# A change to a kernel

A Trainium2 kernel in raw Bass. Each change is traced through the code before it is run; then its result is given, and at the end why.

## The inputs

From the reference program:

~~~python
D_MODEL = 1024
BATCH = 1
SEQ = 512
DEPTH = 2
HEAD_DIM = 64
PLE_DIM = 256
GRID_W = 64
ROPE_THETA = 10000.0
RMS_EPS = 1e-6
D_FF = 2816
A_HEADS = 12
A_KV_HEADS = 4
A_GROUP = A_HEADS // A_KV_HEADS
A_RADIUS = 128
B_PAIRS = ((128, 1), (512, 4), (2048, 16))
B_SLOTS = 4
B_HEADS = B_SLOTS * len(B_PAIRS)
C_HEADS = D_MODEL // HEAD_DIM
NA_KH = 8
NA_KW = 16
A_Q = A_HEADS * HEAD_DIM
A_KV = A_KV_HEADS * HEAD_DIM
B_W = B_HEADS * HEAD_DIM
AB_IN = A_Q + 2 * A_KV + 3 * B_W
AB_OUT = A_Q + B_SLOTS * HEAD_DIM
C_IN = 3 * C_HEADS * HEAD_DIM
C_OUT = C_HEADS * HEAD_DIM
N_EVEN = (DEPTH + 1) // 2
N_ODD = DEPTH // 2
NEG_INF = -1e30
DEPTH_2 = 1
EPS = 1e-6
D_MIX = D_MODEL
HG_HEADS = 4
HG_DK = 128
HG_DV = 128
HG_WIDTH = HG_HEADS * HG_DV
HG_CHUNK = 64
NSA_HEADS = 8
NSA_KV_GROUPS = 2
NSA_HD = 64
NSA_WIDTH = NSA_HEADS * NSA_HD
NSA_KV = NSA_KV_GROUPS * NSA_HD
CMP_BLOCK = 32
CMP_STRIDE = 16
CMP_HIDDEN = 256
SEL_BLOCK = 64
N_SEL = 16
WINDOW = 512
Q_BLOCK = 128
TOP_K = 8
def setup_inputs(seed=0):
    out = dict(first_inputs(seed))
    for name, value in second_inputs(seed + 1).items():
        if name != "x":
            out[name + "_2"] = value
    return out
def setup_inputs(seed=0):
    import zlib
    import numpy as np
    out = dict(_drawn_inputs(seed))
    spreads = {}
    factors = {'sink_a': 56.32,
     'norm1_g_2': 2.969,
     'hg_norm_g_2': 16.467,
     'cmp_pos_k_2': 8.0,
     'cmp_b1_k_2': 60.97,
     'cmp_pos_v_2': 14.085,
     'cmp_b1_v_2': 64.0,
     'final_g_2': 7.93,
     'norm2_g_2': 4.7,
     'router_bias_2': 3.366}
    for name, (base, spread) in spreads.items():
        noise = np.random.default_rng([zlib.crc32(name.encode()), seed]).standard_normal(out[name].shape)
        drawn = base * np.exp(spread * noise) if base else spread * noise
        out[name] = __import__('jax').numpy.asarray(drawn.astype(out[name].dtype))
    for name, factor in factors.items():
        out[name] = (out[name] * factor).astype(out[name].dtype)
    return out
~~~

## The kernel

This version passes the check below. Parts that the changes do not touch are left out, as marked.

~~~python
from contextlib import ExitStack, contextmanager
import numpy as np
import concourse.bass as bass
from concourse import mybir
ALU = mybir.AluOpType
ACT = mybir.ActivationFunctionType
AX = mybir.AxisListType
F32 = mybir.dt.float32
F32R = mybir.dt.float32r
I32 = mybir.dt.int32
P = 128
T = 512
TT = T // P
D = 1024
# ... lines 15 to 17 left out
HD = 64
# ... lines 19 to 22 left out
N_EXP = 64
EXP_H = 256
TOP_K = 8
MAX_BLOCKS = T * TOP_K // P + N_EXP
MIN_BLOCKS = T * TOP_K // P
NS = 3
SCMAX = 384 + 512 + 512
ROUTED_SCALE = 2.5
HG_SCALE = 128 ** -0.5
N_CMP = (T - 32) // 16 + 1
GELU_C = 2.0 * (2.0 / np.pi) ** 0.5
A_PAIRS = [(0, 3), (1, 4), (2, 5), (6, 9), (7, 10), (8, 11)]
N_PAIRS = [(0, 4), (1, 5), (2, 6), (3, 7)]
# ... lines 36 to 69 left out
        self.eng, self.sem, self.n, self.turn = eng, sem, 0, None
# ... lines 71 to 86 left out
def block_kernel(nc, dr, out, stop_at=None):
    with ExitStack() as ctx:
        def sb(name, n):
            return ctx.enter_context(nc.sbuf_tensor(name, [P, n], F32))
        def sem(name):
            return ctx.enter_context(nc.semaphore(name))
        def tiles(ap, n):
            return ap.rearrange("p (a n) -> p a n", n=n)
# ... lines 95 to 97 left out
        xn_buf = sb("xn_buf", KD * T)
# ... lines 99 to 103 left out
        big = sb("big", 16384)
        s_buf = sb("s_buf", NS * SCMAX)
        pt_buf = sb("pt_buf", 2 * SCMAX)
        assert 2 * NF * T <= 16384 + NS * SCMAX + 2 * SCMAX
        mask = sb("mask", 3072)
        rot = sb("rot", 2 * T)
        eye = sb("eye", P)
# ... lines 111 to 113 left out
        sil_buf = sb("sil_buf", 2 * T)
# ... lines 115 to 118 left out
        small = sb("small", 512)
        cols = sb("cols", NCOL)
        mod = sb("mod", 64)
        ps_t = ctx.enter_context(nc.psum_tensor("ps", [P, 8 * T], F32))
        h, xn, mixed = tiles(h_buf[:, :], T), tiles(xn_buf[:, :], T), tiles(mixed_buf[:, :], T)
# ... lines 124 to 128 left out
        ps = tiles(ps_t[:, :], T)
# ... lines 130 to 139 left out
        def col(name):
            a, n = COLS[name]
            return cols[:, a:a + n]
# ... lines 143 to 161 left out
        ada = {n: sem(f"ada_{n}") for n in ("c", "used", "ps", "read")}
# ... lines 163 to 211 left out
        def plan_c():
# ... lines 213 to 215 left out
            for p in range(8):
                for t in range(TT):
                    lo, b = C_LO[t], 2 * (len(units) % 2)
                    slot = len(units) // 2 % 3
                    units.append(dict(
                        mms=[(b + hf, 0, 256, q[64 * hf:64 * hf + 64, p, t * P:t * P + P], kk[64 * hf:64 * hf + 64, p, lo:lo + 256])
# ... lines 222 to 225 left out
                        chunks=[(hf, c * P, v[:, lo // 64 + 2 * c, (2 * p + hf) * HD:(2 * p + hf + 1) * HD])
                                for c in range(2) for hf in range(2)],
                        pair=p, t=t))
            return units
        R_HQ, R_HF, R_HG = 0, 4 * T, 8 * T
        R_NQ, R_NR, R_KCV, R_KSW = 12 * T, 16 * T, 20 * T, 22 * T
        R_VI = 24 * T
        R_VSW = R_VI + TT * T
# ... lines 234 to 261 stand in the diff
        at = pairs = 0
        copies, owner = {"act": 0, "dve": 0}, []
        def piece(eng):
            copies[eng] += 1
            owner.append((eng, copies[eng]))
            return len(owner) - 1, eng, copies[eng]
        for name, units in (("ab", plan_ab()), ("c", plan_c())):
            for j in range(len(units) + 1):
                if j < len(units):
# ... lines 271 to 273 left out
                    un["pieces"] = [(*piece("dve" if (j % 2 == 1 if n == 4 else k == 1) else "act"), 4 * k, min(4 * k + 4, n))
                                    for k in range((n + 3) // 4)]
                if j > 0 and units[j - 1]["last"]:
                    units[j - 1]["spread"] = piece("act")
# ... lines 278 to 287 stand in the diff
        negm_p, den_p, rden_p = ([small[:, a + 8 * j:a + 8 * j + 8] for j in range(2)] for a in (128, 144, 168))
# ... lines 289 to 300 stand in the diff
        cm = {n: sem(f"cm_{n}") for n in ("blk", "g1", "th", "hid", "kv")}
        rt = {n: sem(f"rt_{n}") for n in ("lg", "sig")}
        moe = {n: sem(f"moe_{n}") for n in ("sil", "hid", "dn", "sh")}
# ... lines 304 to 325 left out
        o_out = [sem(f"o_out{s}") for s in range(2)]
        ROWS = 12
# ... lines 328 to 344 left out
        rows = [big[:, r * D:(r + 1) * D] for r in range(ROWS)]
# ... lines 346 to 349 left out
        before, iota_t = mask[:, 0:P], mask[:, P:P + T]
# ... lines 351 to 370 left out
        def each_unit(eng, phase, part, work=None):
# ... lines 372 to 377 left out
            def turn(i, last):
                for j in range(step):
                    if not last or j + 2 < step:
                        part(phase, i, step, j + 2, floats((j + 2) % step))
                    if work is not None:
                        work(i, j)
# ... lines 384 to 392 left out
        def _(sp):
# ... lines 394 to 424 left out
            def stream_down(phase):
                with sp.Fori(0, KD // 2) as i:
                    for j in range(6):
# ... lines 428 to 430 left out
                        sp.dma_start(stage[j % 2][:, 0:n], dr[phase][bass.ds(2 * i + j // 3, 1), :, a:a + n].rearrange(
                            "a p n -> p (a n)")).then_inc(loaded[j % 2], 16)
                        if phase in ADA_PART and j >= 2:
# ... lines 434 to 443 stand in the diff
                    stream(f"gu_{l}_{k}")
                    stream_down(f"down_{l}_{k}")
                elif st.startswith("ple"):
                    l = st[-1]
                    sp.wait_ge(h_ready, NORM_H[f"ple_{l}"])
                    sp.dma_start(p_buf, dr["pT"][int(l), :, :]).then_inc(p_in, 16)
                    stream(f"pg_{l}")
# ... lines 451 to 457 stand in the diff
                    def bias(n):
                        sp.dma_start(mask[:, n % 3 * D:(n % 3 + 1) * D], dr["rpb"][n, :, :]).then_inc(c_bias_in[n % 3], 16)
                    stream("in_c")
                    sp.wait_ge(h_ready, H_AT["mix_0"])
                    sp.wait_ge(ada["ps"], 12)
# ... lines 463 to 472 left out
                    for n in range(3, 16):
                        sp.wait_ge(fo["sc_read"], 2 * (FOLDED["c"]["at"] + 2 * (n - 2)))
                        bias(n)
                    others("out_c")
                elif st == "mix_2":
                    stream("in_2")
# ... lines 479 to 486 stand in the diff
                    sp.wait_ge(h_ready, H_AT["mix_2"])
                    sp.dma_start(mask[:, 0:709], dr["mask_m"]).then_inc(tab["const_in"], 16)
                    others("shared")
                    sp.wait_ge(tab["tok_sb"], TT)
                    sp.dma_start(dr["tok"].rearrange("(t p) n -> p t n", p=P), tok).then_inc(tab["tok_out"], 16)
# ... lines 492 to 549 left out
        def _(pe):
# ... lines 551 to 643 left out
            def folded(name):
# ... lines 645 to 651 left out
                for i in range(len(units) + 3):
# ... lines 653 to 670 left out
                    if i >= 3:
# ... lines 672 to 682 left out
                            last = nc.tensor.matmul(ps[64 * hf:64 * hf + 64, 6 + un["pair"] % 2, un["t"] * P:un["t"] * P + P], v,
                                                    pt_part[j % 2][:, c * P:c * P + P], start=(c < 2), stop=(c >= nk - 2))
                        last.then_inc(fo["pv"], 1)
                        if un["last"]:
                            k = un["spread"][0]
                            pe.wait_ge(fo["rden"], n + 1)
                            bank_free(k)
                            for t in range(TT):
                                for hf in range(2):
                                    rd = rden_p[un["pair"] % 2][:, 4 * hf + t:4 * hf + t + 1].to_broadcast([P, HD])
                                    last = nc.tensor.matmul(ps[64 * hf:64 * hf + 64, 4 + k % 2, t * P:t * P + P], rd, eye[:, :],
# ... lines 694 to 733 stand in the diff
                def values(i):
                    hd, lv = i // 8, i % 8
                    pe.wait_ge(hg["mul"], i + 1)
                    if lv == 0 and hd >= 2:
                        pe.wait_ge(hg["o_out"], hd - 1)
# ... lines 739 to 775 left out
            def compress():
# ... lines 777 to 791 left out
                for kv in range(2):
                    pe.wait_ge(cm["hid"], kv + 1)
                    w2 = tiles(col("w2k" if kv == 0 else "w2v"), HD)
                    hb = s_buf[:, 2048 + kv * 128:2048 + kv * 128 + 124].rearrange("p (j n) -> p j n", j=2)
# ... lines 796 to 805 stand in the diff
                    for k in range(KD):
                        if t == 0:
# ... lines 808 to 895 left out
                pe.sem_inc(bk["dn"], 1)
# ... lines 897 to 930 left out
            for st in STAGES:
# ... lines 932 to 965 left out
                elif st == "mix_2":
                    norm_sum("first")
                    norm_sum("norm1")
                    dense("in_2", "norm1")
# ... lines 970 to 976 stand in the diff
                    router()
# ... lines 978 to 988 left out
        def _(act):
# ... lines 990 to 1022 left out
            def operand(k, *ready, shift=None):
                act.wait_ge(*ready)
                if shift is None:
                    ins = nc.scalar.activation(x_hi[:, k, :], mixed[:, k, :], ACT.Copy)
                else:
                    ins = nc.scalar.activation(x_hi[:, k, :], mixed[:, k, :], ACT.Identity, bias=shift[:, k:k + 1])
                ins.then_inc(x_hi_ready, 1)
            def ffn(st):
# ... lines 1031 to 1033 left out
                def work(i, j):
# ... lines 1035 to 1038 left out
                    else:
                        act.wait_ge(evac_done, i * 2 + (U + 4))
                        nc.scalar.activation(hid_buf[:, bass.ds(i * T, T)], tmp[:, 0, :], ACT.Copy).then_inc(hid_hi_ready, 1)
                weights(f"gu_{l}_{k}", work)
                if st == "ffn1_0":
                    nc.scalar.activation(mod[:, 56:64], col("c"), ACT.Silu).then_inc(ada["c"], 1)
                weights(f"down_{l}_{k}")
            def folded(name):
# ... lines 1047 to 1052 stand in the diff
                        negm, den = negm_p[un["pair"] % 2], den_p[un["pair"] % 2]
                        for hf in range(2):
                            k = 4 * hf + un["t"]
                            act.wait_ge(fo["sc_read"], 2 * (at + i) + hf + 1)
                            if hf == 0 and un["first"] and n >= 2:
                                act.wait_ge(fo["rden"], n - 1)
                            width = sum(m[2] for m in un["masks"][hf])
                            p = s_part[i % 3][:, 768 * hf:768 * hf + width]
                            nc.scalar.activation(p, p, ACT.Exp, scale=-1.0, bias=negm[:, k:k + 1], accum_out=den[:, k:k + 1]
                                                 ).then_inc(fo["exps"], 1)
                        if un["last"] and un["sinks"] is not None:
                            if un["pair"] > 0:
                                act.wait_ge(fo["rden"], n)
                            for hf in range(2):
                                sink = un["sinks"][hf]
# ... lines 1068 to 1122 stand in the diff
                nc.scalar.activation(z, z, ACT.Sigmoid).then_inc(hg["sig"], 1)
                nc.scalar.activation(big[:, R_HG:R_NQ], big[:, R_HG:R_NQ], ACT.Silu).then_inc(hg["sig"], 1)
                gt = big[:, R_GATE:R_GATE + TT * 24]
# ... lines 1126 to 1159 left out
            for st in STAGES:
# ... lines 1161 to 1191 left out
                elif st == "mix_2":
# ... lines 1193 to 1199 left out
                    nc.scalar.activation(small[:, 64:72], small[:, 64:72], ACT.Exp).then_inc(hg["lbe"], 1)
                    hgrn_gates()
                    for kv in range(2):
                        act.wait_ge(cm["th"], kv + 1)
# ... lines 1204 to 1212 stand in the diff
                elif st == "moe":
                    def h_tokens(t):
                        act.wait_ge(tab["xt_ps"], t + 1)
                        b = 2 + 2 * (t % 2)
                        nc.scalar.activation(x_tok[:, t, :], ps_t[:, b * T:b * T + D], ACT.Copy).then_inc(tab["xt_sb"], 1)
# ... lines 1218 to 1276 left out
                    def evacuate(s, i):
                        act.wait_ge(bk["dn"], i * 2 + (s + 2))
                        act.wait_ge(o_out[s], i * 16 + 16)
                        b = 4 + 2 * s
                        nc.scalar.activation(o_sb[s], ps_t[:, b * T:b * T + D], ACT.Copy).then_inc(bk["oev"], 1)
# ... lines 1282 to 1379 left out
        def _(dve):
# ... lines 1381 to 1402 left out
            def operand(name, shift=None):
                for k in range(KD):
                    dve.wait_ge(x_hi_ready, PART_AT[name] + k + 1)
                    hi = x_hi[:, k, :].bitcast(F32)
                    if shift is None:
                        ins = nc.vector.tensor_tensor(x_lo[:, k, :], mixed[:, k, :], hi, ALU.subtract)
                    else:
                        ins = nc.vector.scalar_tensor_tensor(out=x_lo[:, k, :], in0=mixed[:, k, :], scalar=shift[:, k:k + 1],
                                                             in1=hi, op0=ALU.add, op1=ALU.subtract)
                    ins.then_inc(x_ready, 1)
# ... lines 1413 to 1495 left out
            def folded(name):
# ... lines 1497 to 1500 left out
                    link(nc.vector.tensor_scalar(nsink, col("sink"), -1.0, None, ALU.mult))
                for i in range(len(units) + 5):
# ... lines 1503 to 1545 left out
                    if i >= 5 and units[i - 5]["last"]:
# ... lines 1547 to 1551 left out
                            m = by_column(m)
                        elif un["pair"] >= 6:
# ... lines 1554 to 1615 stand in the diff
                    blk = s_buf[:, kv * 1024:kv * 1024 + 992].rearrange("p (l g c) -> p g c l", l=16, g=2)
                    src = big[:, R_KCV + kv * T:R_KCV + (kv + 1) * T]
                    for g in range(2):
                        for par in range(2):
                            for half in range(2):
                                r = slice(64 * g, 64 * g + 64)
                                tk = src[r, 16 * half:16 * half + 16 * N_CMP].rearrange("p (c m q) -> p c m q", m=8, q=2)
# ... lines 1623 to 1627 left out
            def compress():
# ... lines 1629 to 1641 left out
                for kv in range(2):
                    x1 = s_buf[:, 2048 + kv * 128:2048 + kv * 128 + 124]
                    t3 = s_buf[:, 2304 + kv * 128:2304 + kv * 128 + 124]
# ... lines 1645 to 1654 stand in the diff
                lg = col("lb")
                m = small[:, 72:76]
                link(nc.vector.tensor_tensor(m, lg[:, 0:4], lg[:, 4:8], ALU.max))
                nc.vector.tensor_tensor(lbs[:, 0:4], lg[:, 0:4], m, ALU.subtract)
                nc.vector.tensor_tensor(lbs[:, 4:8], lg[:, 4:8], m, ALU.subtract).then_inc(hg["lbe"], 1)
# ... lines 1660 to 1902 left out
                        nc.vector.tensor_tensor(y, y, rows[n % ROWS], ALU.add).then_inc(fin["row"], 1)
                        dve.wait_ge(fin["row"], n + 1)
                    link(nc.vector.tensor_tensor(y, y, g2_row, ALU.mult))
                    nc.vector.tensor_tensor(y, y, x_tok[:, t, :], ALU.add).then_inc(fin["sum"], 1)
# ... lines 1907 to 1913 left out
            for st in STAGES:
# ... lines 1915 to 1944 left out
                    dve.sem_inc(FOLDED["ab"]["qkv"], 1)
# ... lines 1946 to 1959 left out
                elif st == "mix_2":
# ... lines 1961 to 1973 left out
                    for k in range(4):
                        dve.wait_ge(units_done, U + k + 1)
                        src = ps[:, k % 2, :]
# ... lines 1977 to 1984 left out
                    compress_blocks()
                    hgrn_gates()
# ... lines 1987 to 1996 stand in the diff
                    norm("norm2", xn)
# ... lines 1998 to 2005 left out
def _halves(w):
    n, _, cols = (u := _units(w, 256)).shape
# ... lines 2008 to 2013 left out
    q, kk = np.arange(P)[:, None], np.arange(896)[None, :]
# ... lines 2015 to 2018 left out
    step = 4 * (ki - qi)
    mask_ab = np.concatenate(
        [where(np.abs(near) <= 128)] + [where(np.abs(step + d) <= 64) for d in range(-3, 4)]
        + [where(np.abs(step) <= 256), where((np.abs(step) <= 1024) & (step % 16 == 0))], axis=1)
# ... lines 2023 to 2032 left out
    mask_n = np.concatenate([causal, where(cmp_ok).reshape(P, TT * 32)], axis=1)
    mask_n = np.concatenate([mask_n, (np.arange(P) >= 31).astype(np.float32)[:, None]], axis=1)
# ... lines 2035 to 2037 left out
        half = 64 >> lv
# ... lines 2039 to 2049 left out
    return dict(mask_ab=mask_ab, mask_c=mask_c, mask_n=mask_n, mask_h=mask_h, mask_m=mask_m, rot=rot,
                eye=np.eye(P, dtype=np.float32))
# ... lines 2052 to 2077 left out
    bias = []
# ... lines 2079 to 2084 left out
    hq, hf, hi, hgt, nq, kc, vc, ks, vs, kw, vw, ng = np.split(
        f("w_in_2")[0], np.cumsum([512] * 5 + [128] * 6).tolist(), axis=1)
# ... lines 2087 to 2094 left out
    gu, dn = f("w_exp_gu_2")[0], f("w_exp_dn_2")[0]
# ... lines 2096 to 2113 left out
def _program(nc, arrays, stop_at=None):
    dr = {n: nc.dram_tensor(f"in_{n}", a.shape, F32, kind="ExternalInput").ap() for n, a in arrays.items()}
    dr["tok"] = nc.dram_tensor("tokens", [T, D], F32, kind="Internal").ap()
    dr["slots"] = nc.dram_tensor("slot_rows", [MAX_BLOCKS, P, D], I32, kind="Internal").ap()
    dr["block_e"] = nc.dram_tensor("block_experts", [1, P], I32, kind="Internal").ap()
# ... lines 2119 to 2128 left out
~~~

## The check

Each version is built for the chip and then run in the instruction-level simulator with its race detector on. The run must end, and the outputs must be finite and agree with the reference within bounds. A version can fail by a data race, a semaphore race, a deadlock, NaN or inf, wrong values, a read of memory that it has not written, or a refusal by the build. The simulator fills memory that was never written with NaN and refuses most reads of bytes that still belong to an earlier tile.

## Change 1, to the kernel above

~~~diff
--- before.py
+++ after.py
@@ -234,28 +234,25 @@
         R_GATE = R_VSW + TT * 256
         R_KCMP = R_GATE + TT * 24
         R_VCMP = R_KCMP + 32
+        N_MASK = 1024
         gates = tiles(big[:, R_GATE:R_GATE + TT * 24], 24)
         kcmp = big[:, R_KCMP:R_KCMP + 32]
-        vcmp = tiles(big[:, R_VCMP:R_VCMP + 2 * HD], HD)
+        vcmp = tiles(big[:, R_VCMP:R_VCMP + 8 * HD], HD)
         def plan_n():
             q, qr = tiles(big[:, R_NQ:R_NR], T), tiles(big[:, R_NR:R_KCV], T)
             kk = tiles(big[:, R_KSW:R_VI], T)
             v = tiles(big[:, R_VSW:R_GATE], 256)
+            rows = [slice(64 * hf, 64 * hf + 64) for hf in range(2)]
             units = []
             for p in range(4):
-                for hf in range(2):
-                    r = slice(64 * hf, 64 * hf + 64)
-                    for t in range(TT):
-                        n = (t + 1) * P
-                        segs = [(qr[r, p, t * P:t * P + P], kk[r, 0, 0:n], mask[:, 384 - t * P:512], 0, n),
-                                (qr[r, p, t * P:t * P + P], kk[r, 1, 0:n], mask[:, 384 - t * P:512], n, n),
-                                (q[r, p, t * P:t * P + P], kcmp[r, :], mask[:, 512 + 32 * t:544 + 32 * t], 2 * n, 32)]
-                        chunks = [(g, g * n + c * P, P, v[:, c, g * P + hf * HD:g * P + hf * HD + HD])
-                                  for g in range(2) for c in range(t + 1)]
-                        chunks.append((2, 2 * n, 32, vcmp[0:32, hf, :]))
-                        units.append(dict(segs=segs, groups=[(0, n), (n, n), (2 * n, 32)], sink=None, chunks=chunks,
-                                          gate=3 * N_PAIRS[p][hf], pair=p, out=4 + p, half=hf, t=t,
-                                          last=hf == 1 and t == TT - 1, first=hf == 0 and t == 0))
+                for t in range(TT):
+                    n, tk = (t + 1) * P, slice(t * P, t * P + P)
+                    units.append(dict(
+                        mms=[(2 * g + hf, n, qr[rows[hf], p, tk], kk[rows[hf], g, 0:n]) for g in range(2) for hf in range(2)],
+                        mask=mask[:, N_MASK + 384 - t * P:N_MASK + 512], n=n, pair=p, t=t, first=t == 0, last=t == TT - 1,
+                        chunks=[(hf, T * (2 * g + hf) + c * P, v[:, c, g * P + hf * HD:g * P + hf * HD + HD])
+                                for c in range(t + 1) for g in range(2) for hf in range(2)],
+                        cmp=[(hf, q[rows[hf], p, tk], kcmp[rows[hf], :], (p * TT + t) * 32) for hf in range(2)]))
             return units
         FOLDED = {}
         fo = {n: sem(f"fo_{n}") for n in ("sc_ready", "sc_read", "exps", "pt_ready", "pts_act", "pts_dve", "pv", "out", "es", "rden")}
@@ -278,10 +275,23 @@
             FOLDED[name] = dict(units=units, at=at, pairs=pairs, mask_in=sem(f"{name}_mask_in"), qkv=sem(f"{name}_qkv"))
             at += len(units)
             pairs += units[-1]["pair"] + 1
-        att = {n: sem(f"att_{n}") for n in ("sc_ready", "sc_read", "negm", "exps", "probs", "pt_ready", "pts", "pv", "out")}
-        ATT = {"n": dict(att, units=plan_n(), at=0, pairs=0, mask_in=sem("n_mask_in"), qkv=sem("n_qkv"), sc=(0,), pt=(3,))}
+        att = {n: sem(f"att_{n}") for n in ("mask_in", "qkv", "sc_ready", "sc_read", "exps", "probs", "pt_ready", "pts", "pv", "out",
+                                            "c_ready", "c_less", "c_exp", "c_probs")}
+        n_units, C_AT, turns_n = plan_n(), 3, 0
+        for j, un in enumerate(n_units):
+            un["pieces"] = list(range(turns_n, turns_n + un["t"] + 1))
+            turns_n += un["t"] + 1
+            if j == C_AT:
+                c_pieces = [turns_n, turns_n + 1]
+                turns_n += 2
         es_ready = sem("es_ready")
         spread_at = [un["spread"][0] for f in FOLDED.values() for un in f["units"] if un["last"]]
+        n_s = [xn_buf[:, 0:2048], xn_buf[:, 2048:4096], s_buf[:, 0:2048]]
+        n_pt = [pt_buf[:, 0:2048], s_buf[:, 2048:4096]]
+        n_neg, n_den = ([small[:, a + 4 * j:a + 4 * j + 4] for j in range(2)] for a in (0, 8))
+        n_rden, n_fac = small[:, 16:20], small[:, 24:28]
+        c_p, c_pt = mask[:, 1792:2816], sil_buf[:, :]
+        c_max, c_den, c_fac = small[:, 328:360], small[:, 360:392], small[:, 392:424]
         s_part = [xn_buf[:, 0:1536], xn_buf[:, 1536:3072], s_buf[:, 0:1536]]
         pt_part = [pt_buf[:, 0:1536], s_buf[:, 1536:3072]]
         v_shifted = sem("v_shifted")
@@ -289,12 +299,6 @@
         es_p, nsink = small[:, 160:168], small[:, 184:196]
         r_sb = acc[:, :]
         c_bias_in = [sem(f"c_bias_in{s}") for s in range(3)]
-        mx = small[:, 0:8]
-        negm = small[:, 8:16]
-        den = small[:, 16:24]
-        es = small[:, 24:26]
-        fac = small[:, 32:40]
-        rden = small[:, 40:48]
         p_in, p_upper, p_parted = sem("p_in"), sem("p_upper"), sem("p_parted")
         hg = {n: sem(f"hg_{n}") for n in ("mask_in", "sig", "ln_in", "ln", "diff", "e", "ql", "kl", "qk", "mul", "pv",
                                           "ex", "kx", "x_ps", "x_sb", "o_sq", "o_sum", "o_std", "o_out", "lbe")}
@@ -434,10 +438,6 @@
                             if j == 2:
                                 sp.wait_ge(units_done, BASE[phase][0])
                             load_ada(ADA_PART[phase], i, j - 2)
-            def att_mask(name, ap, n, after=None):
-                if after is not None:
-                    sp.wait_ge(*after)
-                sp.dma_start(mask[:, 0:n], dr[ap]).then_inc((ATT if name == "n" else FOLDED)[name]["mask_in"], 16)
             for st in STAGES:
                 if st.startswith("ffn"):
                     l, k = st[-1], int(st[3]) - 1
@@ -451,7 +451,8 @@
                     stream(f"pp_{l}")
                 elif st == "mix_0":
                     stream("in_ab")
-                    att_mask("ab", "mask_ab", 1536, (ada["ps"], 4))
+                    sp.wait_ge(ada["ps"], 4)
+                    sp.dma_start(mask[:, 0:1536], dr["mask_ab"]).then_inc(FOLDED["ab"]["mask_in"], 16)
                     stream("v_ab")
                     stream("out_ab")
                 elif st == "mix_1":
@@ -479,8 +480,8 @@
                     stream("tok_2")
                     sp.wait_ge(h_ready, H_AT["mix_1"])
                     sp.dma_start(mask[:, 0:1024], dr["mask_h"]).then_inc(hg["mask_in"], 16)
+                    sp.dma_start(mask[:, N_MASK:N_MASK + 641], dr["mask_n"]).then_inc(att["mask_in"], 16)
                     stream("cmp")
-                    att_mask("n", "mask_n", 641, (hg["o_out"], 4))
                     stream("out_2")
                 elif st == "moe":
                     first_two("shared")
@@ -694,40 +695,58 @@
                                                             start=True, stop=True)
                             last.then_inc(fo["pt_ready"], 1)
                 pe.wait_ge(evacuated["act"], units[-1]["spread"][2])
-            def attention(name):
-                a = ATT[name]
-                units, ns, np_ = a["units"], len(a["sc"]), len(a["pt"])
-                pe.wait_ge(a["qkv"], 1)
+            def gated():
+                units = n_units
+                pe.wait_ge(att["qkv"], 1)
+                def turn(k, srcs):
+                    if k >= 2:
+                        pe.wait_ge(att["pts"], k - 1)
+                    for c, src in enumerate(srcs):
+                        last = nc.tensor.transpose(ps[:, 4 + k % 2, c * P:c * P + P], src, eye[:, :])
+                    last.then_inc(att["pt_ready"], 1)
                 for i in range(len(units) + 3):
                     if i < len(units):
-                        if i >= ns:
-                            pe.wait_ge(a["sc_read"], a["at"] + i - ns + 1)
-                        for g, (q, kk, _, _, n) in enumerate(units[i]["segs"]):
-                            last = nc.tensor.matmul(ps[:, a["sc"][i % ns] + g, 0:n], q, kk, start=True, stop=True)
-                        last.then_inc(a["sc_ready"], 1)
+                        if i > 0:
+                            pe.wait_ge(att["sc_read"], 4 * i)
+                        for b, n, q, kk in units[i]["mms"]:
+                            last = nc.tensor.matmul(ps[:, b, 0:n], q, kk, start=True, stop=True)
+                        last.then_inc(att["sc_ready"], 1)
+                    if i == 0:
+                        for un in units:
+                            for hf, q, kk, c in un["cmp"]:
+                                last = nc.tensor.matmul(ps[:, 6 + hf, c:c + 32], q, kk, start=True, stop=True)
+                        last.then_inc(att["c_ready"], 1)
                     if 2 <= i <= len(units) + 1:
                         j = i - 2
                         un = units[j]
-                        pe.wait_ge(a["probs"], j + 1)
-                        if j >= np_:
-                            pe.wait_ge(a["pts"], a["at"] + j - np_ + 1)
-                        for c, (g, c0, n, _) in enumerate(un["chunks"]):
-                            b = a["pt"][j % np_] + c // 4
-                            last = nc.tensor.transpose(ps[0:n, b, (c % 4) * P:(c % 4) * P + P],
-                                                       s_buf[:, (j % NS) * SCMAX + c0:(j % NS) * SCMAX + c0 + n], eye[:, :])
-                        last.then_inc(a["pt_ready"], 1)
+                        pe.wait_ge(att["probs"], j + 1)
+                        for m, k in enumerate(un["pieces"]):
+                            turn(k, [n_s[j % 3][:, a:a + P] for _, a, _ in un["chunks"][4 * m:4 * m + 4]])
+                        if j == C_AT:
+                            pe.wait_ge(att["c_probs"], 1)
+                            for hf in range(2):
+                                turn(c_pieces[hf], [c_p[:, T * hf + p * P:T * hf + p * P + P] for p in range(4)])
                     if i >= 3:
                         j = i - 3
                         un = units[j]
-                        pe.wait_ge(a["pts"], a["at"] + j + 1)
+                        pe.wait_ge(att["pts"], un["pieces"][-1] + 1)
                         if un["first"] and un["pair"] >= 2:
-                            pe.wait_ge(a["out"], a["pairs"] + un["pair"] - 1)
-                        o = ps[64 * un["half"]:64 * un["half"] + 64, 6 + un["pair"] % 2, un["t"] * P:un["t"] * P + P]
-                        for c, (_, _, n, v) in enumerate(un["chunks"]):
-                            b0 = (j % 2) * SCMAX + c * P
-                            last = nc.tensor.matmul(o, v, pt_buf[0:n, b0:b0 + P],
-                                                    start=(c == 0), stop=(c == len(un["chunks"]) - 1))
-                        last.then_inc(a["pv"], 1)
+                            pe.wait_ge(att["out"], un["pair"] - 1)
+                        elif un["first"]:
+                            pe.wait_ge(att["c_less"], 1)
+                        if un["last"] and un["pair"] == 0:
+                            pe.wait_ge(att["pts"], c_pieces[-1] + 1)
+                        b = 6 + un["pair"] % 2
+                        for c, (hf, _, v) in enumerate(un["chunks"]):
+                            last = nc.tensor.matmul(ps[64 * hf:64 * hf + 64, b, un["t"] * P:un["t"] * P + P], v,
+                                                    n_pt[j % 2][:, c * P:c * P + P], start=(un["first"] and c < 2), stop=False)
+                        if un["last"]:
+                            for t in range(TT):
+                                for hf in range(2):
+                                    a = T * hf + un["pair"] * P
+                                    last = nc.tensor.matmul(ps[64 * hf:64 * hf + 64, b, t * P:t * P + P], vcmp[:, 2 * t + hf, :],
+                                                            c_pt[:, a:a + P], start=False, stop=(t == TT - 1))
+                        last.then_inc(att["pv"], 1)
             def hgrn():
                 q, kk = tiles(big[:, R_HQ:R_HF], T), tiles(big[:, R_HF:R_HG], T)
                 v = tiles(big[:, R_VI:R_VSW], T)
@@ -796,10 +815,12 @@
                     for g in range(2):
                         for j in range(2):
                             if kv == 0:
-                                o, a, b = ps[64 * g:64 * g + 64, 4, 0:N_CMP], w2[:, j, :], hb[:, j, g * 31:g * 31 + 31]
-                            else:
-                                o, a, b = ps[0:N_CMP, 5, g * HD:g * HD + HD], hb[:, j, g * 31:g * 31 + 31], w2[:, j, :]
-                            last = nc.tensor.matmul(o, a, b, start=(j == 0), stop=(j == 1))
+                                last = nc.tensor.matmul(ps[64 * g:64 * g + 64, 4, 0:N_CMP], w2[:, j, :], hb[:, j, g * 31:g * 31 + 31],
+                                                        start=(j == 0), stop=(j == 1))
+                                continue
+                            for r in range(0, P, 32):
+                                last = nc.tensor.matmul(ps[r:r + N_CMP, 5, g * HD:g * HD + HD], hb[:, j, g * 31:g * 31 + 31], w2[:, j, :],
+                                                        start=(j == 0), stop=(j == 1))
                     last.then_inc(cm["kv"], 1)
             def router():
                 for t in range(TT):
@@ -970,7 +991,7 @@
                     token_major("tok_2")
                     compress()
                     hgrn()
-                    attention("n")
+                    gated()
                     dense("out_2", "out_2")
                 elif st == "moe":
                     token_major_h()
@@ -1047,6 +1068,22 @@
                 a = FOLDED[name]
                 units, at = a["units"], a["at"]
                 for i in range(len(units) + 4):
+                    if i >= 4 and units[i - 4]["last"]:
+                        n = a["pairs"] + units[i - 4]["pair"]
+                        k = units[i - 4]["spread"][0]
+                        act.wait_ge(fo["pt_ready"], k + 1)
+                        if n > 0:
+                            act.wait_ge(fo["out"], n)
+                        nc.scalar.activation(r_sb, ps[:, 4 + k % 2, :], ACT.Copy).then_inc(fo["pts_act"], 1)
+                    if 2 <= i <= len(units) + 1:
+                        j = i - 2
+                        for k, eng, _, c0, c1 in units[j]["pieces"]:
+                            if eng == "act":
+                                act.wait_ge(fo["pt_ready"], k + 1)
+                                if j >= 2:
+                                    act.wait_ge(fo["pv"], at + j - 1)
+                                nc.scalar.activation(pt_part[j % 2][:, c0 * P:c1 * P], ps[:, 4 + k % 2, 0:(c1 - c0) * P], ACT.Copy
+                                                     ).then_inc(fo["pts_act"], 1)
                     if i < len(units):
                         un = units[i]
                         n = a["pairs"] + un["pair"]
@@ -1068,55 +1105,35 @@
                                 last = nc.scalar.activation(es_p[:, 4 * hf:4 * hf + 4], negm[:, 4 * hf:4 * hf + 4], ACT.Exp,
                                                             bias=col("sink")[:, sink:sink + 1])
                             last.then_inc(es_ready, 1)
-                    if i >= 4 and units[i - 4]["last"]:
-                        n = a["pairs"] + units[i - 4]["pair"]
-                        k = units[i - 4]["spread"][0]
-                        act.wait_ge(fo["pt_ready"], k + 1)
-                        if n > 0:
-                            act.wait_ge(fo["out"], n)
-                        nc.scalar.activation(r_sb, ps[:, 4 + k % 2, :], ACT.Copy).then_inc(fo["pts_act"], 1)
-                    if 2 <= i <= len(units) + 1:
-                        j = i - 2
-                        for k, eng, _, c0, c1 in units[j]["pieces"]:
-                            if eng == "act":
-                                act.wait_ge(fo["pt_ready"], k + 1)
-                                if j >= 2:
-                                    act.wait_ge(fo["pv"], at + j - 1)
-                                nc.scalar.activation(pt_part[j % 2][:, c0 * P:c1 * P], ps[:, 4 + k % 2, 0:(c1 - c0) * P], ACT.Copy
-                                                     ).then_inc(fo["pts_act"], 1)
-            def attention(name):
-                a = ATT[name]
-                units, np_ = a["units"], len(a["pt"])
+            def gated():
+                units = n_units
+                def evacuate(k, o):
+                    act.wait_ge(att["pt_ready"], k + 1)
+                    nc.scalar.activation(o, ps[:, 4 + k % 2, :], ACT.Copy).then_inc(att["pts"], 1)
                 for i in range(len(units) + 2):
-                    if i < len(units):
-                        un, b = units[i], i % 2
-                        act.wait_ge(a["negm"], i + 1)
-                        if i >= 2:
-                            act.wait_ge(a["probs"], i - 1)
-                        if un["sink"] is not None:
-                            nc.scalar.activation(es[:, b:b + 1], negm[:, 4 * b:4 * b + 1], ACT.Exp,
-                                                 bias=col("sink")[:, un["sink"]:un["sink"] + 1])
-                        for g, (c0, n) in enumerate(un["groups"]):
-                            p = s_buf[:, (i % NS) * SCMAX + c0:(i % NS) * SCMAX + c0 + n]
-                            last = nc.scalar.activation(p, p, ACT.Exp, bias=negm[:, 4 * b + g:4 * b + g + 1],
-                                                        accum_out=den[:, 4 * b + g:4 * b + g + 1])
-                        last.then_inc(a["exps"], 1)
                     if i >= 2:
                         j = i - 2
-                        un, b = units[j], j % 2
-                        act.wait_ge(a["pt_ready"], a["at"] + j + 1)
                         if j >= 2:
-                            act.wait_ge(a["pv"], a["at"] + j - 1)
-                        full = sum(c[2] == P for c in un["chunks"])
-                        bank = a["pt"][j % np_]
-                        src = ps_t[:, bank * T:bank * T + full * P]
-                        last = nc.scalar.activation(pt_buf[:, b * SCMAX:b * SCMAX + full * P], src, ACT.Copy)
-                        if full < len(un["chunks"]):
-                            n = un["chunks"][-1][2]
-                            last = nc.scalar.activation(
-                                pt_buf[0:n, b * SCMAX + full * P:b * SCMAX + full * P + P],
-                                ps_t[0:n, bank * T + full * P:bank * T + full * P + P], ACT.Copy)
-                        last.then_inc(a["pts"], 1)
+                            act.wait_ge(att["pv"], j - 1)
+                        for m, k in enumerate(units[j]["pieces"]):
+                            evacuate(k, n_pt[j % 2][:, m * T:m * T + T])
+                        if j == C_AT:
+                            for hf in range(2):
+                                evacuate(c_pieces[hf], c_pt[:, T * hf:T * hf + T])
+                    if i < len(units):
+                        n = units[i]["n"]
+                        if i >= 2:
+                            act.wait_ge(att["probs"], i - 1)
+                        for g in range(2):
+                            for hf in range(2):
+                                k = 2 * g + hf
+                                act.wait_ge(att["sc_read"], 4 * i + k + 1)
+                                p = n_s[i % 3][:, T * k:T * k + n]
+                                nc.scalar.activation(p, p, ACT.Exp, scale=-1.0, bias=n_neg[i % 2][:, k:k + 1],
+                                                     accum_out=n_den[i % 2][:, k:k + 1]).then_inc(att["exps"], 1)
+                    if i == 1:
+                        act.wait_ge(att["c_less"], 2)
+                        nc.scalar.activation(c_p, c_p, ACT.Exp).then_inc(att["c_exp"], 1)
             def hgrn_gates():
                 z = big[:, R_HF:R_HG]
                 act.wait_ge(evac_done, u("in_2") + 2 + 12)
@@ -1204,9 +1221,9 @@
                         t3 = s_buf[:, 2304 + kv * 128:2304 + kv * 128 + 124]
                         nc.scalar.activation(t3, t3, ACT.Sigmoid, scale=GELU_C).then_inc(cm["g1"], 1)
                     hgrn()
-                    attention("n")
+                    gated()
                     for k in range(KD):
-                        operand(k, *((hg["o_out"], k + 1) if k < 4 else (att["out"], ATT["n"]["pairs"] + k - 3)))
+                        operand(k, *((hg["o_out"], k + 1) if k < 4 else (att["out"], k - 3)))
                     for j in range(2):
                         upper("out_2", 0, 2, j)
                     weights("out_2")
@@ -1554,62 +1571,61 @@
                             o, rd = (x.rearrange("p (t i) -> p t i", t=4) for x in (o, rd))
                             m = by_class(m)
                         nc.vector.tensor_tensor(m, o, rd, ALU.mult).then_inc(fo["out"], 1)
-            def attention(name):
-                a = ATT[name]
-                units, ns = a["units"], len(a["sc"])
-                dve.wait_ge(a["mask_in"], 16)
-                done = 0
+            def gated():
+                units = n_units
+                c32 = lambda ap: ap.rearrange("p (n c) -> p n c", c=32)
+                def compressed(step):
+                    if step == 0:
+                        dve.wait_ge(att["c_ready"], 1)
+                        ok = mask[:, None, N_MASK + 512:N_MASK + 640].to_broadcast([P, 4, P])
+                        for hf in range(2):
+                            ins = nc.vector.tensor_tensor(tiles(c_p[:, T * hf:T * hf + T], P), tiles(ps[:, 6 + hf, :], P), ok, ALU.add)
+                        ins.then_inc(att["c_less"], 1)
+                        dve.wait_ge(att["c_less"], 1)
+                        link(nc.vector.tensor_reduce(c_max, c32(c_p), AX.X, ALU.max))
+                        nc.vector.tensor_tensor(c32(c_p), c32(c_p), c_max[:, :, None].to_broadcast([P, 32, 32]), ALU.subtract
+                                                ).then_inc(att["c_less"], 1)
+                    elif step == 2:
+                        dve.wait_ge(att["c_exp"], 1)
+                        link(nc.vector.tensor_reduce(c_den, c32(c_p), AX.X, ALU.add))
+                        link(nc.vector.reciprocal(c_fac, c_den))
+                        f = c_fac.rearrange("p (h k t) -> p h k t", h=2, k=4)
+                        gt = gates.rearrange("p t (h k g) -> p h k t g", h=2, k=4)
+                        for hf in range(2):
+                            ins = nc.vector.tensor_tensor(f[:, hf], f[:, hf], gt[:, hf, :, :, 0], ALU.mult)
+                        link(ins)
+                    elif step == 3:
+                        nc.vector.tensor_tensor(c32(c_p), c32(c_p), c_fac[:, :, None].to_broadcast([P, 32, 32]), ALU.mult
+                                                ).then_inc(att["c_probs"], 1)
                 for i in range(len(units) + 4):
                     if i < len(units):
-                        un, b = units[i], i % 2
-                        dve.wait_ge(a["sc_ready"], a["at"] + i + 1)
-                        if i >= NS:
-                            dve.wait_ge(a["pt_ready"], a["at"] + i - NS + 1)
-                        if i >= 2:
-                            dve.wait_ge(a["exps"], a["at"] + i - 1)
-                        for g, (_, _, add, c0, n) in enumerate(un["segs"]):
-                            last = nc.vector.tensor_tensor_reduce(
-                                out=s_buf[:, (i % NS) * SCMAX + c0:(i % NS) * SCMAX + c0 + n], in0=ps[:, a["sc"][i % ns] + g, 0:n],
-                                in1=add, scale=1.0, scalar=-3e38, op0=ALU.add, op1=ALU.max,
-                                accum_out=mx[:, 4 * b + g:4 * b + g + 1])
-                        last.then_inc(a["sc_read"], 1)
-                        dve.wait_ge(a["sc_read"], a["at"] + i + 1)
-                        ng = len(un["segs"])
-                        m = mx[:, 4 * b:4 * b + ng]
-                        if un["sink"] is not None:
-                            ins = nc.vector.tensor_scalar(negm[:, 4 * b:4 * b + 1], m,
-                                                          col("sink")[:, un["sink"]:un["sink"] + 1], -1.0, ALU.max, ALU.mult)
-                        elif len(un["groups"]) < ng:
-                            ins = nc.vector.tensor_reduce(negm[:, 4 * b:4 * b + 1], m, AX.X, ALU.max, negate=True)
-                        else:
-                            ins = nc.vector.tensor_scalar(negm[:, 4 * b:4 * b + ng], m, -1.0, None, ALU.mult)
-                        ins.then_inc(a["negm"], 1)
+                        un = units[i]
+                        dve.wait_ge(att["sc_ready"], i + 1)
+                        if i >= 3:
+                            dve.wait_ge(att["pt_ready"], units[i - 3]["pieces"][-1] + 1)
+                        for g in range(2):
+                            for hf in range(2):
+                                k, n = 2 * g + hf, un["n"]
+                                nc.vector.tensor_tensor_reduce(
+                                    out=n_s[i % 3][:, T * k:T * k + n], in0=ps[:, k, 0:n], in1=un["mask"], scale=-1.0, scalar=3e38,
+                                    op0=ALU.add, op1=ALU.min, accum_out=n_neg[i % 2][:, k:k + 1]).then_inc(att["sc_read"], 1)
+                    compressed(i)
                     if 1 <= i <= len(units):
                         j = i - 1
-                        un, b = units[j], j % 2
-                        ng = len(un["groups"])
-                        dve.wait_ge(a["exps"], a["at"] + j + 1)
-                        dn = den[:, 4 * b:4 * b + ng]
-                        if un["sink"] is not None:
-                            link(nc.vector.tensor_tensor(rden[:, 4 * b:4 * b + 1], dn, es[:, b:b + 1], ALU.add))
-                            dn = rden[:, 4 * b:4 * b + 1]
-                        if "gate" in un:
-                            link(nc.vector.reciprocal(rden[:, 4 * b:4 * b + ng], dn))
-                            gt = gates[:, un["t"], un["gate"]:un["gate"] + 3]
-                            nc.vector.tensor_tensor(fac[:, 4 * b:4 * b + 2], rden[:, 4 * b:4 * b + 2], gt[:, 1:3], ALU.mult)
-                            ins = nc.vector.tensor_tensor(fac[:, 4 * b + 2:4 * b + 3], rden[:, 4 * b + 2:4 * b + 3], gt[:, 0:1],
-                                                          ALU.mult)
-                        else:
-                            ins = nc.vector.reciprocal(fac[:, 4 * b:4 * b + ng], dn)
-                        link(ins)
-                        for g, (c0, n) in enumerate(un["groups"]):
-                            p = s_buf[:, (j % NS) * SCMAX + c0:(j % NS) * SCMAX + c0 + n]
-                            ins = nc.vector.tensor_scalar(p, p, fac[:, 4 * b + g:4 * b + g + 1], None, ALU.mult)
-                        ins.then_inc(a["probs"], 1)
+                        un = units[j]
+                        dve.wait_ge(att["exps"], 4 * j + 4)
+                        link(nc.vector.reciprocal(n_rden, n_den[j % 2]))
+                        gt = gates[:, un["t"], :].rearrange("p (h c) -> p h c", h=2)[:, :, 3 * un["pair"] + 1:3 * un["pair"] + 3]
+                        link(nc.vector.tensor_tensor(n_fac.rearrange("p (g h) -> p h g", h=2), n_rden.rearrange("p (g h) -> p h g", h=2),
+                                                     gt, ALU.mult))
+                        for k in range(4):
+                            p = n_s[j % 3][:, T * k:T * k + un["n"]]
+                            ins = nc.vector.tensor_scalar(p, p, n_fac[:, k:k + 1], None, ALU.mult)
+                        ins.then_inc(att["probs"], 1)
                     if i >= 4 and units[i - 4]["last"]:
                         un = units[i - 4]
-                        dve.wait_ge(a["pv"], a["at"] + i - 3)
-                        nc.vector.tensor_copy(mixed[:, un["out"], :], ps[:, 6 + un["pair"] % 2, :]).then_inc(a["out"], 1)
+                        dve.wait_ge(att["pv"], i - 3)
+                        nc.vector.tensor_copy(mixed[:, 4 + un["pair"], :], ps[:, 6 + un["pair"] % 2, :]).then_inc(att["out"], 1)
             def compress_blocks():
                 for kv in range(2):
                     pe_c = col("pe_k" if kv == 0 else "pe_v")
@@ -1645,10 +1661,13 @@
                     dve.wait_ge(cm["g1"], kv + 1)
                     nc.vector.tensor_tensor(x1, x1, t3, ALU.mult).then_inc(cm["hid"], 1)
                 nc.vector.memset(kcmp, 0.0)
-                link(nc.vector.memset(big[0:32, R_VCMP:R_VCMP + 2 * HD], 0.0))
+                link(nc.vector.memset(big[:, R_VCMP:R_VCMP + 8 * HD], 0.0))
                 dve.wait_ge(cm["kv"], 2)
                 nc.vector.tensor_copy(kcmp[:, 0:N_CMP], ps[:, 4, 0:N_CMP])
-                link(nc.vector.tensor_copy(big[0:N_CMP, R_VCMP:R_VCMP + 2 * HD], ps[0:N_CMP, 5, 0:2 * HD]))
+                for t in range(TT):
+                    r = slice(32 * t, 32 * t + N_CMP)
+                    ins = nc.vector.tensor_copy(vcmp[r, 2 * t:2 * t + 2, :], tiles(ps[r, 5, 0:2 * HD], HD))
+                link(ins)
             def hgrn_gates():
                 f = tiles(big[:, R_HF:R_HG], T)
                 lbs = small[:, 64:72]
@@ -1987,10 +2006,10 @@
                     compress()
                     hgrn()
                     g3 = gates[:, 0, :].rearrange("p (n c) -> p n c", c=3)
-                    dve.wait_ge(ATT["n"]["mask_in"], 16)
-                    link(nc.vector.tensor_scalar(g3[:, :, 0], g3[:, :, 0], mask[:, 640:641], None, ALU.mult))
-                    dve.sem_inc(ATT["n"]["qkv"], 1)
-                    attention("n")
+                    dve.wait_ge(att["mask_in"], 16)
+                    link(nc.vector.tensor_scalar(g3[:, :, 0], g3[:, :, 0], mask[:, N_MASK + 640:N_MASK + 641], None, ALU.mult))
+                    dve.sem_inc(att["qkv"], 1)
+                    gated()
                     operand("out_2")
                     residual("out_2", st, mod[:, 16:24])
                 elif st == "moe":
~~~

### Trace

1. Hunks in order.
- Layout: `N_MASK`, `vcmp` widened to 8*HD, and `plan_n` rebuilt as 16 units.
- Setup: new `att` semaphores, `pieces`, `C_AT`, and buffers `n_s`, `n_pt`, `n_neg`, `n_den`, `c_p`, `c_pt`, `c_max`, `c_den`, `c_fac`. `mx`…`rden` go.
- SP: `att_mask` goes, and the mask_n load moves before `stream("cmp")`.
- PE: `gated`, and `compress` writes four copies in bank 5.
- ACT: `folded` is reordered, and `gated` is added.
- DVE: `gated`, wider memset and copies, shifted gate mask.

2. Space. R_VSW = 14336, R_GATE = 15360, R_KCMP = 15456, R_VCMP = 15488. Adding 512 gives 16000, under 16384. `pt_buf` has 2816 columns and 2048 are used. `s_buf` has 4224 and the last use ends at 4096. `c_pt` takes all 1024 of `sil_buf`. In `mask`, mask_h is 0:1024, mask_n 1024:1665, `c_p` 1792:2816, of 3072. The `small` fields end at 424 of 512. Within the new set nothing overlaps.

3. Does the earlier mask load hit live data? It follows `sp.wait_ge(h_ready, H_AT["mix_1"])`, after the mix that used `mask` for its bias. The mask_h load has the same wait and a disjoint range, and the old o_out wait protected only 0:641. Whether an unprinted hgrn line uses columns above 1024 cannot be read.

4. Compressed-branch values. kcmp rows 64*g hold group g, and `N_PAIRS[p][hf]` is p + 4*hf, so rows hf match. The score of pair p, tile t goes to bank 6+hf, columns (4p+t)*32; p=3, t=3 ends at 512. Every matmul has start=True, but that clears bits rather than data, and the columns are disjoint. In `c_p` the row index is n = 16*hf + 4*p + t, which is `(h k t)` of `c_fac`; the gates `(h k g)` have head 4h+k and branch 0. All agree. The mask broadcast [P,4,P] lays out (t,32) for each pair.

5. Does the transposed form multiply the right rows? Transposing `c_p[:, T*hf+p*P:...]` gives partition 32t+c. `vcmp[:, 2*t+hf, :]` is nonzero only at rows 32t..32t+30, so one K=128 matmul selects tile t. Could unwritten rows bring NaN? `memset(big[:, R_VCMP:R_VCMP + 8 * HD], 0.0)` is linked before the copies, and all columns of `c_pt` are filled by two four-block turns. Fully masked rows become finite uniform values and the first tile's gate column zeroes them.

6. Compress outputs at `ps[r:r + N_CMP, 5, ...]`, r = 0, 32, 64, 96. The Trainium skill, on tensor-engine tiling, allows output starts at those four positions. M=31 stays in one quadrant. The g=1 start clears bits while g=0 data remains, already complete. The DVE copies keep partitions, for example 96:127 to 96:127. Legal.

7. Main scores: `mms` goes to banks 2g+hf. Adjacent matmuls from different row tiles hit different banks, which is what the skill's PSUM page requires. DVE stores p = -(s+mask), the minimum is -max, and ACT's `scale=-1.0` with bias `n_neg` gives exp(s-max). Width n = (t+1)*128 equals the mask slice width. Factor index 2g+hf matches the `(g h)` rearrange, and the gates slice 3p+1:3p+3 gives the branches.

8. PV accumulation. For pair 0, t=0, chunks 0 and 1 (hf 0 and 1) have start=True, clearing bank 6 on quadrants 0-1 and 2-3. Chunks 2 and 3 add. At t=1..3 the columns have clear bits: first write overwrites, later ones add. The compressed matmuls then add on all four tiles. Could start at t=0 erase another open sum in the bank? Only once per pair, and pair 2 waits `att["out"]` 1.

9. Semaphores, first trips. PE i=0: scores, cmp, c_ready. DVE i=0: four sc_read, then bank 6 and 7 reads raise c_less to 1, then the subtraction to 2. PE i=1 waits sc_read 4. ACT i=1: exps of unit 1, then c_less 2, c_exp. DVE i=2 waits c_exp; i=3 raises c_probs. PE i=2 transposes unit 0 after probs 1, raised at DVE i=1. No cycle.

10. Middle trips. Pieces are 0; 1,2; 3-5; 6-9; then c_pieces 10,11; unit 4 begins at 12. At i=5 PE's piece 6 waits pts 5, reached at ACT i=4. ACT i=5 waits pv 2, from PE i=4, and evacuates 6..11 in the same order. PE i=6 needs pts 12 before the first `c_pt` read. The PE wait k-1 frees piece k-2's bank, so banks 4 and 5 are safe.

11. Reuse. `n_s` slot i%3 waits unit i-3's last transpose. `n_neg` i%2: DVE at i has already waited exps of i-2. `n_den`: ACT waits probs i-1. `n_pt`: pv j-1. The single `n_fac` is rewritten by the same DVE queue after a linked reciprocal, and `n_rden` after the linked product that read it, so earlier readers precede the writer.

12. Banks 6 and 7 between cmp and PV: pairs 0 and 1 take `pe.wait_ge(att["c_less"], 1)`, raised by the second of two reads on DVE's FIFO. Pairs 2 and 3 wait out 1 and 2.

13. Last trips: PE ends at i=18 with unit 15, ACT at 17, DVE at 19 copying pair 3 after pv 16. `operand` then waits out k-3, up to 4. Met.

14. The ACT reorder in `folded`. Now iteration i waits for the transposes of unit i-2 before the exps of unit i. Does PE iteration i need exps of unit i? Its transposes are of unit i-2, whose exps ACT issued two iterations before. The spread of unit i-4 is PE iteration i-1, and a wait there cannot need exps of unit i, since unit i's scores come later in PE order. The index order stays pieces(i-3), spread(i-4), pieces(i-2). The pv wait is met at PE i-1. No cycle in the printed lines.

15. Old scratch owners: PE runs hgrn before `gated`, and DVE raises qkv after its own hgrn, so the new writes to `xn_buf`, `s_buf` and `pt_buf` follow it. Tok_2's reads of xn precede on PE. Hidden users of removed names such as `att_mask` cannot be checked.

16. No printed line yields a fault. The riskiest new access is the PV write into bank 6 or 7 over compressed scores, closed by the c_less wait. Remaining risk is hidden scratch in `mask` or `big`, or a builder rule. Forecast: the version passes.

Verdict before the run: it passes the check (chance of passing: 79 in 100).

### Result

The version passed the check. It also gave the right result on a Trainium2 chip.

## Why change 1 passed

A near version failed with a data race:

~~~text
PsumBankConflict: PSUM bank conflict (core 0): PE WRITE(ps) and the earlier PE WRITE(ps) both use PSUM bank 6, partitions 0-31, and nothing orders them: the earlier instruction is PE instruction #11303 and engine PE is only synchronized with PE instructions through #11266. PSUM collision: two Tensor Engine matmuls from different row tiles (stationary operands at SBUF partitions 0 and 32, tiling mode 32x64) write the same PSUM bank quadrant (partitions 0-63 and 0-63) without ordering. The PE array runs different row tiles of one tiling mode concurrently; on trn2 this is NRT error 1004 (PSUM_COLLISION) at 4 or more fp32 columns per matmul and silently wrong sums at 1-2 columns.
[cut]
~~~

From that version to this one:

~~~diff
--- before.py
+++ after.py
@@ -238,5 +238,5 @@
         gates = tiles(big[:, R_GATE:R_GATE + TT * 24], 24)
         kcmp = big[:, R_KCMP:R_KCMP + 32]
-        vcmp = tiles(big[:, R_VCMP:R_VCMP + 2 * HD], HD)
+        vcmp = tiles(big[:, R_VCMP:R_VCMP + 8 * HD], HD)
         def plan_n():
             q, qr = tiles(big[:, R_NQ:R_NR], T), tiles(big[:, R_NR:R_KCV], T)
@@ -743,9 +743,8 @@
                         if un["last"]:
                             for t in range(TT):
-                                r = slice(32 * t, 32 * t + 32)
                                 for hf in range(2):
                                     a = T * hf + un["pair"] * P
-                                    last = nc.tensor.matmul(ps[64 * hf:64 * hf + 64, b, t * P:t * P + P], vcmp[r, hf, :],
-                                                            c_pt[r, a:a + P], start=False, stop=(t == TT - 1))
+                                    last = nc.tensor.matmul(ps[64 * hf:64 * hf + 64, b, t * P:t * P + P], vcmp[:, 2 * t + hf, :],
+                                                            c_pt[:, a:a + P], start=False, stop=(t == TT - 1))
                         last.then_inc(att["pv"], 1)
             def hgrn():
@@ -1663,9 +1662,10 @@
                     nc.vector.tensor_tensor(x1, x1, t3, ALU.mult).then_inc(cm["hid"], 1)
                 nc.vector.memset(kcmp, 0.0)
-                link(nc.vector.memset(big[:, R_VCMP:R_VCMP + 2 * HD], 0.0))
+                link(nc.vector.memset(big[:, R_VCMP:R_VCMP + 8 * HD], 0.0))
                 dve.wait_ge(cm["kv"], 2)
                 nc.vector.tensor_copy(kcmp[:, 0:N_CMP], ps[:, 4, 0:N_CMP])
-                for r in range(0, P, 32):
-                    ins = nc.vector.tensor_copy(big[r:r + N_CMP, R_VCMP:R_VCMP + 2 * HD], ps[r:r + N_CMP, 5, 0:2 * HD])
+                for t in range(TT):
+                    r = slice(32 * t, 32 * t + N_CMP)
+                    ins = nc.vector.tensor_copy(vcmp[r, 2 * t:2 * t + 2, :], tiles(ps[r, 5, 0:2 * HD], HD))
                 link(ins)
             def hgrn_gates():
~~~

The place most likely to break is the gated PV sum, where each pair's eight compressed-branch products (four tiles, two halves) are added into the same PSUM bank, 6 or 7, as the selected and window branches. The near version sliced both operands by `r = slice(32 * t, 32 * t + 32)`, so t=0 and t=1 used stationary rows starting at SBUF partitions 0 and 32. Its message names that case: "different row tiles (stationary operands at SBUF partitions 0 and 32, tiling mode 32x64)" writing bank 6, partitions 0-63. The skill's PSUM page gives the same rule: different row tiles may not write one bank quadrant at the same time.

Here the operands are `vcmp[:, 2 * t + hf, :]` and `c_pt[:, a:a + P]`, all 128 partitions, as are those of the other two branches, so every matmul of that sum starts at row 0 and there is one row tile. Tile t is picked by data instead: `memset(big[:, R_VCMP:R_VCMP + 8 * HD], 0.0)` zeroes all eight slots, and the copies with `r = slice(32 * t, 32 * t + N_CMP)` fill only rows 32t to 32t+30 of slots 2t and 2t+1. The other rows of `c_pt` then meet zeros.

The trace in hindsight. The forecast was right. Step 5 holds the deciding lines: the K=128 product and the zeroed slots; it justified them by values, not by row tiles. The row-tile rule was applied only in step 7, to the scores, where hf 0 and 1 go to different banks; step 8 did not ask it of the PV bank, and step 16 named the c_less wait as the riskiest place instead. Step 6 is right: the part on row and column tiling of the skill's TensorE matmul page gives the output starts 0/32/64/96. The run settles the doubts about hidden hgrn mask columns (step 3) and hidden users of removed names (step 15) for the simulator, and the correct chip result agrees.

To carry over. When matmuls with K below 128 add into one PSUM bank, check the start partition of each stationary operand: different row tiles of one tiling mode into one bank quadrant collide unless ordered, while full-height operands with zeroed rows keep a single row tile.
